# A change to a kernel

A Trainium2 kernel in raw Bass for eight cores. Each change is traced through the code before it is run; then its result is given, and at the end why.

## The inputs

From the reference program:

~~~python
D_MODEL = 1024
BATCH = 16
SEQ = 2048
DEPTH = 1
NSA_HEADS = 8
NSA_KV_HEADS = 2
NSA_GROUP = NSA_HEADS // NSA_KV_HEADS
HEAD_DIM = 64
CMP_BLOCK = 32
CMP_STRIDE = 16
CMP_HIDDEN = 256
SEL_BLOCK = 64
SEL_TOPK = 8
WINDOW = 256
WIN_QBLOCK = 128
FORCE_SCORE = 1.0e4
RET_HEADS = 4
RET_QK_DIM = 64
RET_V_DIM = 128
RET_CHUNK = 128
D_FF = 4 * D_MODEL
ROPE_THETA = 10000.0
EPS = 1e-6
NEG_INF = -1.0e30
NSA_Q_DIM = NSA_HEADS * HEAD_DIM
NSA_KV_DIM = NSA_KV_HEADS * HEAD_DIM
NSA_GATE_DIM = 3 * NSA_HEADS
RET_QK_WIDTH = RET_HEADS * RET_QK_DIM
RET_V_WIDTH = RET_HEADS * RET_V_DIM
MIX_WIDTH = NSA_Q_DIM + RET_V_WIDTH
IN_SIZES = [NSA_Q_DIM, NSA_KV_DIM, NSA_KV_DIM, NSA_KV_DIM, NSA_KV_DIM, NSA_KV_DIM, NSA_KV_DIM,
            NSA_GATE_DIM, RET_QK_WIDTH, RET_QK_WIDTH, RET_V_WIDTH, RET_V_WIDTH]
IN_WIDTH = sum(IN_SIZES)
def setup_inputs(seed: int = 0) -> dict:
    key = jax.random.key(seed)
    ks = jax.random.split(key, 16)
    nrm = lambda k, shape, s: jax.random.normal(k, shape, jnp.float32) * s
    L = DEPTH
    return {
        "x": nrm(ks[0], (BATCH, SEQ, D_MODEL), 1.0),
        "ln1_w": 1.0 + nrm(ks[1], (L, D_MODEL), 0.02),
        "w_in": nrm(ks[2], (L, D_MODEL, IN_WIDTH), D_MODEL ** -0.5),
        "q_norm_w": 1.0 + nrm(ks[3], (L, HEAD_DIM), 0.02),
        "k_norm_w": 1.0 + nrm(ks[4], (L, 3, HEAD_DIM), 0.02),
        "cmp_pe_k": nrm(ks[5], (L, CMP_BLOCK, HEAD_DIM), 0.02),
        "cmp_pe_v": nrm(ks[6], (L, CMP_BLOCK, HEAD_DIM), 0.02),
        "cmp_wk1": nrm(ks[7], (L, CMP_BLOCK * HEAD_DIM, CMP_HIDDEN), (CMP_BLOCK * HEAD_DIM) ** -0.5),
        "cmp_wk2": nrm(ks[8], (L, CMP_HIDDEN, HEAD_DIM), CMP_HIDDEN ** -0.5),
        "cmp_wv1": nrm(ks[9], (L, CMP_BLOCK * HEAD_DIM, CMP_HIDDEN), (CMP_BLOCK * HEAD_DIM) ** -0.5),
        "cmp_wv2": nrm(ks[10], (L, CMP_HIDDEN, HEAD_DIM), CMP_HIDDEN ** -0.5),
        "ret_norm_w": 1.0 + nrm(ks[11], (L, RET_HEADS, RET_V_DIM), 0.02),
        "w_out": nrm(ks[12], (L, MIX_WIDTH, D_MODEL), MIX_WIDTH ** -0.5),
        "ln2_w": 1.0 + nrm(ks[13], (L, D_MODEL), 0.02),
        "w_up": nrm(ks[14], (L, D_MODEL, D_FF), D_MODEL ** -0.5),
        "w_down": nrm(ks[15], (L, D_FF, D_MODEL), D_FF ** -0.5),
    }
~~~

## The kernel

This version passes the check below. Parts that the changes do not touch are left out, as marked.

~~~python
from contextlib import ExitStack
import numpy as np
import concourse.bass as bass
import concourse.mybir as mybir
from concourse.bass_utils import run_bass_kernel_spmd
F32 = mybir.dt.float32
BF16 = mybir.dt.bfloat16
ALU = mybir.AluOpType
AF = mybir.ActivationFunctionType
NEG = -30000.0
S = 2048
D = 1024
CH = 512
NCH_FULL = S // CH
EPS = 1e-6
def _consts():
    c = {}
    c["c_ident"] = np.eye(128, dtype=np.float32)
    R = np.zeros((64, 64), np.float32)
    for m in range(32):
        R[m, m + 32] = -1.0
        R[m + 32, m] = 1.0
    rt = np.zeros((128, 128), np.float32)
# ... lines 24 to 44 left out
    E = np.zeros((32, S), np.float32)
# ... lines 46 to 59 left out
    bias = np.where(forced, 1.0e4, np.where(valid, 0.0, -1.0)).astype(np.float32)
    c["c_selbias"] = np.ascontiguousarray(bias.reshape(16, 128, 32).transpose(1, 0, 2))
    H = 4
# ... lines 63 to 77 left out
def build(NB=2, NCH=NCH_FULL, consts=None):
    nc = bass.Bass("TRN2", target_bir_lowering=False)
    gamma_c = consts["_gamma_c"]
    NT = NB * NCH
    def din(name, shape):
        return nc.dram_tensor(name, list(shape), F32, kind="ExternalInput").ap()
    x_d = din("x", [NB, S, D])
    w_in_d = din("w_in", [D, 2840])
# ... lines 86 to 92 left out
    lnw1_d = din("ln1_t", [128, 8])
    lnw2_d = din("ln2_t", [128, 8])
    qkw_d = din("qkw_t", [128, 4])
    pek_d = din("pek_t", [128, 16])
    pev_d = din("pev_t", [128, 16])
    retw_d = din("retw", [1, 512])
    cd = {k: din(k, v.shape) for k, v in consts.items() if not k.startswith("_")}
    out_d = nc.dram_tensor("out", [NB, S, D], F32, kind="ExternalOutput").ap()
    pe, act, dve, pool, sp = nc.tensor, nc.scalar, nc.vector, nc.gpsimd, nc.sync
    with ExitStack() as es:
        def sb(name, shape, dt=F32):
            return es.enter_context(nc.sbuf_tensor("sb_" + name, list(shape), dt))[:]
        ident = sb("ident", [128, 128], BF16)
        rt = sb("rt", [128, 128], BF16)
        onesb = sb("onesb", [128, 128], BF16)
        cos = sb("cos", [128, S], F32)
        sin = sb("sin", [128, S], F32)
        cmpmask = sb("cmpmask", [128, S], BF16)
# ... lines 111 to 117 left out
        lnw1 = sb("lnw1", [128, 8], F32)
        lnw2 = sb("lnw2", [128, 8], F32)
        qkw = sb("qkw", [128, 4], F32)
        pek = sb("pek", [128, 16], BF16)
        pev = sb("pev", [128, 16], BF16)
# ... lines 123 to 126 left out
        epsb = sb("epsb", [128, 1], F32)
        biasH = sb("biasH", [128, 4], F32)
# ... lines 129 to 139 left out
        xh = sb("xh", [128, 4, D], F32)
        tokb = sb("tokb", [128, 4, D], BF16)
        T8 = [sb(f"T8_{i}", [128, 8, CH], BF16) for i in range(2)]
        QT = sb("QT", [96, 8, CH], BF16)
# ... lines 144 to 150 left out
        ss = sb("ss", [128, 8 * NT], F32)
        rstd = sb("rstd", [128, 8 * NT], F32)
# ... lines 153 to 160 left out
        PT = [sb(f"PT{i}", [128, CH], BF16) for i in range(4)]
        HT = sb("HT", [128, 2, 64], BF16)
# ... lines 163 to 175 left out
        stv = sb("stv", [128, 4], F32)
        actT = [sb(f"actT{i}", [128, 4, CH], BF16) for i in range(2)]
        relu_t = sb("relu_t", [128, CH], F32)
        WS = [sb(f"WS{i}", [128, 4096], BF16) for i in range(4)]
        bank = [es.enter_context(nc.psum_tensor(f"pb{i}", [128, 512], F32))[:] for i in range(8)]
        bankh = [b.bitcast(BF16) for b in bank]
        names = ["const_in", "const_sw", "dve_init", "x_in", "xs_in", "x_out",
                 "pe_ln", "pe_proj", "pe_cmp", "pe_score", "pe_pv", "pe_ret", "pe_wout", "pe_up", "pe_down",
                 "act_ln", "act_proj", "act_cmp", "act_exp", "act_mask", "act_ret", "act_mix", "act_up",
                 "dve_ln", "dve_proj", "dve_cmp", "dve_branch", "dve_topk", "dve_ret", "dve_res",
                 "ws_in0", "ws_in1", "ws_in2", "ws_in3"]
        sems = {nm: es.enter_context(nc.semaphore(nm)) for nm in names}
        count = dict.fromkeys(names, 0)
        tok = {}
        def up(name, by=1):
            count[name] += by
            return sems[name], by
        def at(name):
            return sems[name], count[name]
        keys = ["CK0", "CV0"]
        for n in range(NT):
            keys += [(n, k) for k in ("S0", "S1", "S2", "S3", "S4", "S5", "CK", "CV", "O0", "O1")]
            for fc in range(8):
                keys += [(n, "U", fc), (n, "D", fc)]
        item = {k: i for i, k in enumerate(keys)}
        def wslot(key, pattern, **kw):
            return WS[item[key] % 4].rearrange(pattern, **kw)
        evac = [None] * 8
        turn = {"A": 0, "B": 0}
        def ring(which):
            turn[which] += 1
            return (turn[which] - 1) % 5 if which == "A" else 5 + (turn[which] - 1) % 3
        NTASK = 11
        KEY = ["S0"] * 4 + ["S1"] + ["S2"] * 2 + ["S3"] * 4
        COL = [0, 128, 256, 384, 0, 0, 256, 0, 128, 256, 384]
        WCOL = [0] * 4 + [1, 2, 3] + [None] * 4
        def rope_dst(n, i):
            t0 = (n % NCH) * CH
            if i < 4:
# ... lines 215 to 223 left out
            return (r[:, 2 * j, :], 0), (r[:, 2 * j + 1, :], 64)
        def attention_order(n):
            ci = n % NCH
            pieces = [("ret", n, s, p) for s in range(4) for p in range(9)][::-1]
# ... lines 228 to 256 left out
        def order():
            yield ("load",)
            yield ("init",)
            yield ("biasH", 0)
            yield ("wfree", "CK0")
            yield ("biasH", 1)
            yield ("wfree", "CV0")
            for n in range(NT):
                yield ("xload", n)
                yield ("tail", n)
                if n == 0:
                    for t in range(4):
                        yield ("ln", 0, "x", t)
                    for t in range(4):
                        yield ("T", 0, "x", t)
                for k in range(NTASK + 2):
                    yield ("proj", n, k)
                    if k == 4:
                        yield ("vc", n)
# ... lines 276 to 289 left out
                    yield ("rg", n, t)
                yield ("wfree", (n, "S5"))
                for kv in range(2):
                    yield ("cmp1", n, kv)
                    yield ("wfree", (n, "CK" if kv == 0 else "CV"))
                    yield ("cmp2", n, kv)
                yield ("cmp3", n)
# ... lines 297 to 329 left out
        def pe_program():
            for st in order():
                kind = st[0]
                if kind == "init":
                    pe.wait_ge(*tok["const", 0])
                    pe.wait_ge(*tok["const", 1])
                    pe.wait_ge(*tok["init"])
                elif kind == "biasH":
                    kv = st[1]
                    b = kv
                    pek_or_v = pev if kv else pek
                    w1 = wslot(keys[kv], "p (i m) -> p i m", i=16)
                    pe.wait_ge(*tok["w", keys[kv]])
                    for mh in range(2):
                        for i in range(16):
                            mm = pe.matmul(bank[kv][:, mh:mh + 1], w1[:, i, mh * 128:(mh + 1) * 128],
                                           pek_or_v[:, i:i + 1], start=i == 0, stop=i == 15, skip_group_check=True)
                    mm.then_inc(*up("pe_cmp"))
                    tok["bias", kv] = tok["wlast", keys[kv]] = at("pe_cmp")
                elif kind == "T":
                    _, n, what, t = st
                    for half in range(2):
                        b = ring("A")
                        pe.wait_ge(*tok["rows", n, what, t])
                        if what == "m":
                            pe.wait_ge(*tok["ret_out", n, t])
# ... lines 356 to 442 left out
                    mm.then_inc(*up("pe_proj"))
                    tok["rg", n, t] = b, at("pe_proj")
                    tok["wlast", (n, "S5")] = at("pe_proj")
                elif kind == "cmp1":
                    _, n, kv = st
                    key = (n, "CV" if kv else "CK")
                    src = vcw if kv else kcw
                    w1 = wslot(key, "p (i m) -> p i m", i=16)
                    pe.wait_ge(*tok["w", key])
                    pe.wait_ge(*tok["vc_rows" if kv else "kc_rows", n])
                    for mh in range(2):
                        b = ring("A")
                        pe.wait_ge(*evac[b])
                        for i in range(16):
                            mm = pe.matmul(bank[b][:, 0:64].rearrange("p (g c) -> p g c", g=2),
                                           w1[:, i, mh * 128:(mh + 1) * 128], src[:, :, 2 * i:2 * i + 512:16],
                                           start=i == 0, stop=i == 15, skip_group_check=True)
                        mm.then_inc(*up("pe_cmp"))
                        tok["hid", n, kv, mh] = b, at("pe_cmp")
                    tok["wlast", key] = at("pe_cmp")
                elif kind == "cmp2":
# ... lines 464 to 466 left out
                    for g in range(2):
                        b = ring("A")
                        pe.wait_ge(*evac[b])
                        for mh in range(2):
                            mm = pe.matmul(bank[b][0:64, 0:32], w2[:, mh, :], HT[:, mh, g * 32:(g + 1) * 32],
                                           start=mh == 0, stop=mh == 1, skip_group_check=True)
                        mm.then_inc(*up("pe_cmp"))
                        tok["kvcmp", n, kv, g] = b, at("pe_cmp")
                elif kind == "cmp3":
# ... lines 476 to 652 left out
        def act_program():
            slots = 0
            for st in order():
                kind = st[0]
                if kind == "init":
                    act.wait_ge(*tok["const", 0])
                    act.wait_ge(*tok["const", 1])
                    act.wait_ge(*tok["init"])
                elif kind == "ln":
                    _, n, what, t = st
                    col = 8 * n + (4 if what == "h" else 0) + t
# ... lines 664 to 666 left out
                    elif n > 0:
                        act.wait_ge(*tok["xs", n, t])
                    else:
                        act.wait_ge(*tok["x", n])
                    if ("rows_read", t) in tok:
                        act.wait_ge(*tok["rows_read", t])
                    act.activation(tokb[:, t, :], src, AF.Square,
                                   accum_out=ss[:, col:col + 1]).then_inc(*up("act_ln"))
                    act.wait_ge(*at("act_ln"))
                    act.activation(rstd[:, col:col + 1], ss[:, col:col + 1], AF.Sqrt, bias=epsb,
                                   scale=1.0 / D).then_inc(*up("act_ln"))
                    tok["sd", n, what, t] = at("act_ln")
                elif kind == "T" and st[2] == "m":
                    _, n, what, t = st
                    for half in range(2):
# ... lines 682 to 703 left out
                elif kind == "rope_norm":
                    _, n, j = st
                    if 0 <= j < NTASK and WCOL[j] is not None:
# ... lines 707 to 709 left out
                        if j >= 2 or n > 0:
                            act.wait_ge(*(tok["qn", n, j - 2] if j >= 2 else tok["qn", n - 1, 6]))
                        act.activation(rs, bank[b], AF.Ln, bias=epsb).then_inc(*up("act_proj"))
                        evac[b] = at("act_proj")
                        act.wait_ge(*at("act_proj"))
                        act.activation(rs, rs, AF.Exp, scale=-0.5).then_inc(*up("act_proj"))
                        tok["rs", n, j] = at("act_proj")
                    elif 0 <= j < NTASK:
# ... lines 718 to 740 left out
                    evac[b] = tok["rgs", n] = at("act_proj")
                elif kind == "cmp1":
                    _, n, kv = st
                    for mh in range(2):
                        b, ready = tok["hid", n, kv, mh]
                        act.wait_ge(*ready)
                        if n == 0 and kv == 0 and mh == 0:
                            act.wait_ge(*tok["biasH"])
                        act.activation(HT[:, mh, :], bank[b][:, 0:64], AF.Silu,
                                       bias=biasH[:, kv * 2 + mh:kv * 2 + mh + 1]).then_inc(*up("act_cmp"))
                        evac[b] = tok["hidT", n, kv] = at("act_cmp")
                elif kind in ("c_score", "w_score", "s_score"):
# ... lines 753 to 756 left out
                    if ("PT_read", slot) in tok:
                        act.wait_ge(*tok["PT_read", slot])
                    act.activation(PT[slot][:, lo:hi], bank[b][:, lo:hi], AF.Exp, scale=0.125).then_inc(*up("act_exp"))
                    evac[b] = tok["exp", st[1:], kind[0]] = at("act_exp")
                    tok["PT", st[1:], kind[0]] = slot, lo, hi
# ... lines 762 to 769 left out
                elif kind == "ret":
                    _, n, s, p = st
                    if p == 2:
# ... lines 773 to 779 left out
                        for hr in range(4):
                            a = act.activation(ysq[:, hr, :], bank[b][:, hr * 128:(hr + 1) * 128], AF.Square,
                                               accum_out=st1[:, n, s, 4 + hr:5 + hr])
                        a.then_inc(*up("act_ret"))
                        evac[b] = tok["stats", n, s] = at("act_ret")
                    elif p == 5:
                        act.wait_ge(*tok["var", n, s])
                        act.activation(stv, stv, AF.Sqrt, bias=epsb).then_inc(*up("act_ret"))
                        tok["ysd", n, s] = at("act_ret")
                        act.wait_ge(*tok["state", n, s])
                        act.activation(state_bf, state, AF.Copy).then_inc(*up("act_ret"))
                        tok["state_bf", n + (s == 3), (s + 1) % 4] = at("act_ret")
                    elif p == 7:
                        act.wait_ge(*tok["yscale", n, s])
                        act.wait_ge(*tok["stats", n, s])
                        for hr in range(4):
                            a = act.activation(ysb[s % 2][:, hr, :], ysb[s % 2][:, hr, :], AF.Identity,
                                               bias=st2[:, hr:hr + 1], scale=stv[:, hr:hr + 1])
                        a.then_inc(*up("act_ret"))
                        tok["ynorm", n, s] = at("act_ret")
                elif kind == "mix":
# ... lines 801 to 818 left out
        def dve_program():
            chains = 0
            for st in order():
                kind = st[0]
                if kind == "load":
# ... lines 824 to 830 left out
                    dve.memset(ss, 0.0)
                    dve.memset(st1, 0.0).then_inc(*up("dve_init"))
                    tok["init"] = at("dve_init")
                    evac[:] = [tok["init"]] * 8
                elif kind == "init":
                    dve.wait_ge(*tok["const", 0])
                    dve.wait_ge(*tok["const", 1])
                    dve.wait_ge(*tok["init"])
                elif kind == "biasH":
                    kv = st[1]
                    dve.wait_ge(*tok["bias", kv])
                    dve.tensor_copy(biasH[:, kv * 2:kv * 2 + 2], bank[kv][:, 0:2]).then_inc(*up("dve_cmp"))
                    evac[kv] = tok["biasH"] = at("dve_cmp")
                elif kind == "tail":
                    _, n = st
                    if n % NCH == 0:
# ... lines 847 to 859 left out
                elif kind == "ln":
                    _, n, what, t = st
                    col = 8 * n + (4 if what == "h" else 0) + t
                    src = xs if what == "x" and n > 0 else xh[:, t, :]
                    dve.wait_ge(*tok["sd", n, what, t])
                    dve.reciprocal(rstd[:, col:col + 1], rstd[:, col:col + 1]).then_inc(*up("dve_ln"))
                    dve.wait_ge(*at("dve_ln"))
                    dve.tensor_scalar(tokb[:, t, :], src, rstd[:, col:col + 1], None, ALU.mult).then_inc(*up("dve_ln"))
                    tok["rows", n, what, t] = at("dve_ln")
                elif kind == "T" and st[2] != "m":
                    _, n, what, t = st
                    lnw, dst = (lnw1, T8[0]) if what == "x" else (lnw2, T8[1])
                    for half in range(2):
                        b, ready = tok["T", n, what, t, half]
                        dve.wait_ge(*ready)
                        dve.tensor_tensor(dst[:, half * 4:(half + 1) * 4, t * 128:(t + 1) * 128],
                                          bankh[b][:, 0:512].rearrange("p (j q) -> p j q", j=4),
                                          lnw[:, half * 4:(half + 1) * 4].unsqueeze(2).broadcast_to([128, 4, 128]),
                                          ALU.mult).then_inc(*up("dve_ln"))
                        evac[b] = tok["feat", n, what, t] = at("dve_ln")
                elif kind == "rope_norm":
# ... lines 881 to 887 left out
                elif kind == "rope":
                    _, n, i = st
                    if 0 <= i < NTASK:
# ... lines 891 to 897 left out
                        dve.wait_ge(*ready)
                        dve.tensor_tensor(v, bank[b], sin[:, t0:t0 + CH], ALU.mult).then_inc(*up("dve_proj"))
                        evac[b] = at("dve_proj")
                        dve.wait_ge(*at("dve_proj"))
# ... lines 902 to 913 left out
                        tok["roped", n, i] = at("dve_proj")
                        if i == 4:
                            tok["kc_rows", n] = at("dve_proj")
                elif kind == "cmp2":
                    _, n, kv = st
                    c0 = 32 * (n % NCH) - 1
                    dst = vcmpT if kv else kcmpT
                    for g in range(2):
# ... lines 922 to 925 left out
                        else:
                            a = dve.tensor_copy(dst[:, g, c0:c0 + 32], bank[b][0:64, 0:32])
                        a.then_inc(*up("dve_cmp"))
                        evac[b] = tok["vcmpT" if kv else "kcmp", n, g] = at("dve_cmp")
                elif kind == "cmp3":
                    _, n = st
                    for g in range(2):
                        b, ready = tok["vcmp", n, g]
                        dve.wait_ge(*ready)
                        dve.tensor_copy(vcmp_aug[:, g, 0:64], bankh[b][:, 0:64]).then_inc(*up("dve_cmp"))
                        evac[b] = tok["vcmp_aug", n, g] = at("dve_cmp")
                elif kind == "branch":
# ... lines 938 to 949 left out
                    dve.wait_ge(*at("dve_branch"))
                    dve.reciprocal(rdi[x], rd[x]).then_inc(*up("dve_branch"))
                    dve.wait_ge(*at("dve_branch"))
                    dve.tensor_tensor(ff[x], rdi[x], gate, ALU.mult).then_inc(*up("dve_branch"))
# ... lines 954 to 986 left out
                elif kind == "ret":
                    _, n, s, p = st
                    y = ysb[s % 2]
                    if p == 0:
                        b, ready = tok["kzT", n, s]
                        dve.wait_ge(*ready)
                        dve.tensor_tensor(kz, bankh[b][:, 0:256].rearrange("p (h d) -> p h d", h=4),
                                          zeta8.unsqueeze(2).broadcast_to([128, 4, 64]), ALU.mult).then_inc(*up("dve_ret"))
                        evac[b] = tok["kz", n, s] = at("dve_ret")
                    elif p == 1:
                        for hr in range(4):
                            b, ready = tok["inner", n, s, hr]
                            dve.wait_ge(*ready)
                            dve.tensor_tensor(innb[hr], bank[b][:, 0:128], dmatp[:, hr, :],
                                              ALU.mult).then_inc(*up("dve_ret"))
                            evac[b] = tok["innb", n, s] = at("dve_ret")
                    elif p == 3:
                        dve.wait_ge(*tok["stats", n, s])
                        dve.tensor_scalar(stm, st1[:, n, s, 0:4], 1.0 / 128, None, ALU.mult).then_inc(*up("dve_ret"))
                        dve.wait_ge(*at("dve_ret"))
                        dve.tensor_tensor(stv, stm, stm, ALU.mult).then_inc(*up("dve_ret"))
                        dve.wait_ge(*at("dve_ret"))
                        dve.scalar_tensor_tensor(stv, st1[:, n, s, 4:8], 1.0 / 128, stv, ALU.mult,
                                                 ALU.subtract).then_inc(*up("dve_ret"))
                        tok["var", n, s] = at("dve_ret")
                    elif p == 4:
# ... lines 1013 to 1015 left out
                        for hr in range(4):
                            a = dve.scalar_tensor_tensor(state[:, hr, :], state[:, hr, :], gamma_c[hr],
                                                         bank[b][0:64, hr * 128:(hr + 1) * 128], ALU.mult, ALU.add)
                        a.then_inc(*up("dve_ret"))
                        evac[b] = tok["state", n, s] = at("dve_ret")
                    elif p == 6:
                        dve.wait_ge(*tok["ysd", n, s])
                        dve.reciprocal(stv, stv).then_inc(*up("dve_ret"))
                        dve.wait_ge(*at("dve_ret"))
                        dve.scalar_tensor_tensor(st2, stm, -1.0, stv, ALU.mult, ALU.mult).then_inc(*up("dve_ret"))
                        tok["yscale", n, s] = at("dve_ret")
                    elif p == 8:
                        dve.wait_ge(*tok["ynorm", n, s])
                        dve.wait_ge(*tok["rgs", n])
                        dve.tensor_tensor(y, y, retw.rearrange("p (h v) -> p h v", h=4),
                                          ALU.mult).then_inc(*up("dve_ret"))
                        dve.wait_ge(*at("dve_ret"))
                        dve.tensor_tensor(tokb[:, s, 512:1024].rearrange("p (h v) -> p h v", h=4), y,
                                          rgs[:, s, :].rearrange("p (h v) -> p h v", h=4),
                                          ALU.mult).then_inc(*up("dve_ret"))
                        tok["ret_out", n, s] = tok["ysb_read", s % 2] = at("dve_ret")
                elif kind == "wout":
                    _, n, t = st
                    if t == 0:
                        dve.wait_ge(*tok["x", n])
                    for nh in range(2):
                        b, ready = tok["wout", n, t, nh]
                        dst = xh[:, t, nh * 512:(nh + 1) * 512]
                        dve.wait_ge(*ready)
                        dve.tensor_tensor(dst, dst, bank[b], ALU.add).then_inc(*up("dve_res"))
                        evac[b] = tok["res", n, t] = tok["added", t, nh] = at("dve_res")
                elif kind == "down":
# ... lines 1048 to 1051 left out
                    dve.wait_ge(*tok["added", t, nh])
                    dve.tensor_tensor(dst, dst, bank[b], ALU.add).then_inc(*up("dve_res"))
                    evac[b] = tok["added", t, nh] = tok["done", n] = at("dve_res")
                yield
        def cols(w, a, b):
            return w[:, a:b].rearrange("(kc p) n -> p kc n", p=128)
        def pool_program():
            def load(i):
                key = keys[i]
                slot = WS[i % 4]
                name = f"ws_in{i % 4}"
                kind = key[1] if isinstance(key, tuple) else key[:2]
                w8 = slot.rearrange("p (kc n) -> p kc n", kc=8)
                if kind == "S1":
                    pool.dma_start(w8[:, :, 0:256], cols(w_in_d, 512, 768)).then_inc(*up(name, 16))
                elif kind in ("S0", "S2", "S3", "S4", "S5"):
                    c0 = {"S0": 0, "S2": 768, "S3": 1304, "S4": 1816, "S5": 2328}[kind]
                    pool.dma_start(w8, cols(w_in_d, c0, c0 + 512)).then_inc(*up(name, 16))
                elif kind in ("CK", "CV"):
                    wd = wk1_d if kind == "CK" else wv1_d
                    pool.dma_start(slot.rearrange("p (i m) -> p i m", i=16),
                                   wd.rearrange("(i p) m -> p i m", p=128)).then_inc(*up(name, 16))
                elif kind in ("O0", "O1"):
                    c0 = 512 * int(kind[1])
                    pool.dma_start(w8, cols(w_out_d, c0, c0 + 512)).then_inc(*up(name, 16))
                elif kind == "U":
                    c0 = key[2] * 512
                    pool.dma_start(w8, cols(w_up_d, c0, c0 + 512)).then_inc(*up(name, 16))
                else:
                    c0 = key[2] * 512
                    pool.dma_start(slot.rearrange("p (fs n) -> p fs n", fs=4),
                                   w_down_d[c0:c0 + 512, :].rearrange("(fs p) n -> p fs n", p=128)
                                   ).then_inc(*up(name, 16))
                tok["w", key] = at(name)
            for st in order():
                kind = st[0]
                if kind == "load":
                    for dst, key in ((ident, "c_ident"), (rt, "c_rt"), (onesb, "c_ones"), (cmpmask, "c_cmpmask"),
                                     (trile, "c_trile"), (trigt, "c_trigt"), (ovl, "c_ovl")):
                        pool.dma_start(dst, cd[key]).then_inc(*up("const_sw", 16))
                    for g in range(2):
                        pool.dma_start(ksT[64:96, g, :], cd["c_E"]).then_inc(*up("const_sw", 16))
                    pool.dma_start(pek, pek_d).then_inc(*up("const_sw", 16))
                    pool.dma_start(pev, pev_d).then_inc(*up("const_sw", 16))
                    pool.dma_start(wg, cols(w_in_d, 1280, 1304)).then_inc(*up("const_sw", 16))
                    pool.dma_start(wk2, wk2_d.rearrange("(mh p) d -> p mh d", p=128)).then_inc(*up("const_sw", 16))
                    pool.dma_start(wv2, wv2_d.rearrange("(mh p) d -> p mh d", p=128)).then_inc(*up("const_sw", 16))
                    tok["const", 0] = at("const_sw")
                    for i in range(4):
                        load(i)
                elif kind == "wfree":
                    i = item[st[1]] + 4
                    if i < len(keys):
                        pool.wait_ge(*tok["wlast", st[1]])
                        load(i)
                yield
        def sp_program():
            for st in order():
                kind = st[0]
                if kind == "load":
                    for dst, src in ((cos, cd["c_cos"]), (sin, cd["c_sin"]), (selbias, cd["c_selbias"]),
                                     (dmatp, cd["c_dmatp"]), (zeta8, cd["c_zeta8"]), (xit, cd["c_xi"]),
                                     (lnw1, lnw1_d), (lnw2, lnw2_d), (qkw, qkw_d),
                                     (retw, retw_d.broadcast_to([128, 512]))):
                        sp.dma_start(dst, src).then_inc(*up("const_in", 16))
                    tok["const", 1] = at("const_in")
                elif kind == "xload":
                    _, n = st
                    t0 = (n % NCH) * CH
                    if n > 0:
                        sp.wait_ge(*tok["stored", n - 1])
                    sp.dma_start(xh, x_d[n // NCH, t0:t0 + CH, :].rearrange("(t p) d -> p t d", p=128)
                                 ).then_inc(*up("x_in", 16))
                    tok["x", n] = at("x_in")
                elif kind == "xs":
                    _, n, t = st
                    r0 = (n % NCH) * CH + t * 128
                    sp.wait_ge(*(tok["rows", n, "x", t - 1] if t else tok["ret_out", n - 1, 3]))
                    sp.dma_start(xs, x_d[n // NCH, r0:r0 + 128, :]).then_inc(*up("xs_in", 16))
                    tok["xs", n, t] = at("xs_in")
                elif kind == "store":
                    _, n = st
                    t0 = (n % NCH) * CH
                    sp.wait_ge(*tok["done", n])
                    sp.dma_start(out_d[n // NCH, t0:t0 + CH, :].rearrange("(t p) d -> p t d", p=128), xh
                                 ).then_inc(*up("x_out", 16))
                    tok["stored", n] = at("x_out")
                elif kind == "end":
                    sp.wait_ge(*at("x_out"))
                yield
        programs = [pe_program(), act_program(), dve_program(), pool_program(), sp_program()]
# ... lines 1143 to 1146 left out
_CONSTS = None
def _host_inputs(inputs, NB, cores):
    global _CONSTS
    if _CONSTS is None:
        _CONSTS = _consts()
# ... lines 1152 to 1166 left out
    qkw = np.stack([qn, kn[0], kn[1], kn[2]], axis=1)
# ... lines 1168 to 1178 left out
def kernel(**inputs):
    global _CONSTS
    if _CONSTS is None:
        _CONSTS = _consts()
    n = 8
    NB = 2
    nc = build(NB=NB, NCH=NCH_FULL, consts=_CONSTS)
    maps = _host_inputs(inputs, NB, n)
    res = run_bass_kernel_spmd(nc, maps, core_ids=list(range(n)))
    out = np.concatenate([r["out"] for r in res.results], axis=0)
    return out.astype(np.float32)
~~~

## The check

Each version is built for the chip and then run in the instruction-level simulator with its race detector on. The run must end, and the outputs must be finite and agree with the reference within bounds. A version can fail by a data race, a semaphore race, a deadlock, NaN or inf, wrong values, a read of memory that it has not written, or a refusal by the build. The simulator fills memory that was never written with NaN and refuses most reads of bytes that still belong to an earlier tile.

## Change 1, to the kernel above

~~~diff
--- before.py
+++ after.py
@@ -97,6 +97,7 @@
     pev_d = din("pev_t", [128, 16])
     retw_d = din("retw", [1, 512])
     cd = {k: din(k, v.shape) for k, v in consts.items() if not k.startswith("_")}
+    kept_d = nc.dram_tensor("kept", [26, 128, 4096], BF16, kind="Internal").ap()
     out_d = nc.dram_tensor("out", [NB, S, D], F32, kind="ExternalOutput").ap()
     pe, act, dve, pool, sp = nc.tensor, nc.scalar, nc.vector, nc.gpsimd, nc.sync
     with ExitStack() as es:
@@ -179,11 +180,12 @@
         WS = [sb(f"WS{i}", [128, 4096], BF16) for i in range(4)]
         bank = [es.enter_context(nc.psum_tensor(f"pb{i}", [128, 512], F32))[:] for i in range(8)]
         bankh = [b.bitcast(BF16) for b in bank]
-        names = ["const_in", "const_sw", "dve_init", "x_in", "xs_in", "x_out",
+        names = ["const_in", "const_sw", "dve_init", "ident_in", "lnw1_in", "x_in0", "x_in1", "x_in2", "x_in3", "xs_in", "x_out",
                  "pe_ln", "pe_proj", "pe_cmp", "pe_score", "pe_pv", "pe_ret", "pe_wout", "pe_up", "pe_down",
                  "act_ln", "act_proj", "act_cmp", "act_exp", "act_mask", "act_ret", "act_mix", "act_up",
                  "dve_ln", "dve_proj", "dve_cmp", "dve_branch", "dve_topk", "dve_ret", "dve_res",
-                 "ws_in0", "ws_in1", "ws_in2", "ws_in3"]
+                 "ws_in0", "ws_in1", "ws_in2", "ws_in3", "kept_in0", "kept_in1", "kept_in2", "kept_in3",
+                 "kept_out0", "kept_out1", "kept_out2", "kept_out3"]
         sems = {nm: es.enter_context(nc.semaphore(nm)) for nm in names}
         count = dict.fromkeys(names, 0)
         tok = {}
@@ -192,14 +194,17 @@
             return sems[name], by
         def at(name):
             return sems[name], count[name]
-        keys = ["CK0", "CV0"]
+        keys = []
         for n in range(NT):
             keys += [(n, k) for k in ("S0", "S1", "S2", "S3", "S4", "S5", "CK", "CV", "O0", "O1")]
             for fc in range(8):
                 keys += [(n, "U", fc), (n, "D", fc)]
         item = {k: i for i, k in enumerate(keys)}
+        PER = 26
+        def width(i):
+            return 2048 if keys[i][1] == "S1" else 4096
         def wslot(key, pattern, **kw):
-            return WS[item[key] % 4].rearrange(pattern, **kw)
+            return WS[item[key] % 4][:, 0:width(item[key])].rearrange(pattern, **kw)
         evac = [None] * 8
         turn = {"A": 0, "B": 0}
         def ring(which):
@@ -257,10 +262,6 @@
         def order():
             yield ("load",)
             yield ("init",)
-            yield ("biasH", 0)
-            yield ("wfree", "CK0")
-            yield ("biasH", 1)
-            yield ("wfree", "CV0")
             for n in range(NT):
                 yield ("xload", n)
                 yield ("tail", n)
@@ -269,6 +270,7 @@
                         yield ("ln", 0, "x", t)
                     for t in range(4):
                         yield ("T", 0, "x", t)
+                    yield ("consts",)
                 for k in range(NTASK + 2):
                     yield ("proj", n, k)
                     if k == 4:
@@ -290,6 +292,8 @@
                     yield ("rg", n, t)
                 yield ("wfree", (n, "S5"))
                 for kv in range(2):
+                    if n == 0:
+                        yield ("bias", kv)
                     yield ("cmp1", n, kv)
                     yield ("wfree", (n, "CK" if kv == 0 else "CV"))
                     yield ("cmp2", n, kv)
@@ -331,21 +335,11 @@
             for st in order():
                 kind = st[0]
                 if kind == "init":
+                    pe.wait_ge(*tok["ident"])
+                    pe.wait_ge(*tok["init"])
+                elif kind == "consts":
                     pe.wait_ge(*tok["const", 0])
                     pe.wait_ge(*tok["const", 1])
-                    pe.wait_ge(*tok["init"])
-                elif kind == "biasH":
-                    kv = st[1]
-                    b = kv
-                    pek_or_v = pev if kv else pek
-                    w1 = wslot(keys[kv], "p (i m) -> p i m", i=16)
-                    pe.wait_ge(*tok["w", keys[kv]])
-                    for mh in range(2):
-                        for i in range(16):
-                            mm = pe.matmul(bank[kv][:, mh:mh + 1], w1[:, i, mh * 128:(mh + 1) * 128],
-                                           pek_or_v[:, i:i + 1], start=i == 0, stop=i == 15, skip_group_check=True)
-                    mm.then_inc(*up("pe_cmp"))
-                    tok["bias", kv] = tok["wlast", keys[kv]] = at("pe_cmp")
                 elif kind == "T":
                     _, n, what, t = st
                     for half in range(2):
@@ -443,6 +437,20 @@
                     mm.then_inc(*up("pe_proj"))
                     tok["rg", n, t] = b, at("pe_proj")
                     tok["wlast", (n, "S5")] = at("pe_proj")
+                elif kind == "bias":
+                    kv = st[1]
+                    key = (0, "CV" if kv else "CK")
+                    w1 = wslot(key, "p (i m) -> p i m", i=16)
+                    b = ring("A")
+                    pe.wait_ge(*tok["w", key])
+                    pe.wait_ge(*evac[b])
+                    for mh in range(2):
+                        for i in range(16):
+                            mm = pe.matmul(bank[b][:, mh:mh + 1], w1[:, i, mh * 128:(mh + 1) * 128],
+                                           (pev if kv else pek)[:, i:i + 1], start=i == 0, stop=i == 15,
+                                           skip_group_check=True)
+                    mm.then_inc(*up("pe_cmp"))
+                    tok["bias", kv] = b, at("pe_cmp")
                 elif kind == "cmp1":
                     _, n, kv = st
                     key = (n, "CV" if kv else "CK")
@@ -655,9 +663,10 @@
             for st in order():
                 kind = st[0]
                 if kind == "init":
+                    act.wait_ge(*tok["init"])
+                elif kind == "consts":
                     act.wait_ge(*tok["const", 0])
                     act.wait_ge(*tok["const", 1])
-                    act.wait_ge(*tok["init"])
                 elif kind == "ln":
                     _, n, what, t = st
                     col = 8 * n + (4 if what == "h" else 0) + t
@@ -667,15 +676,18 @@
                     elif n > 0:
                         act.wait_ge(*tok["xs", n, t])
                     else:
-                        act.wait_ge(*tok["x", n])
+                        act.wait_ge(*tok["x", n, t])
                     if ("rows_read", t) in tok:
                         act.wait_ge(*tok["rows_read", t])
                     act.activation(tokb[:, t, :], src, AF.Square,
                                    accum_out=ss[:, col:col + 1]).then_inc(*up("act_ln"))
                     act.wait_ge(*at("act_ln"))
-                    act.activation(rstd[:, col:col + 1], ss[:, col:col + 1], AF.Sqrt, bias=epsb,
+                    act.activation(rstd[:, col:col + 1], ss[:, col:col + 1], AF.Ln, bias=epsb,
                                    scale=1.0 / D).then_inc(*up("act_ln"))
-                    tok["sd", n, what, t] = at("act_ln")
+                    act.wait_ge(*at("act_ln"))
+                    act.activation(rstd[:, col:col + 1], rstd[:, col:col + 1], AF.Exp,
+                                   scale=-0.5).then_inc(*up("act_ln"))
+                    tok["rs1", n, what, t] = at("act_ln")
                 elif kind == "T" and st[2] == "m":
                     _, n, what, t = st
                     for half in range(2):
@@ -741,11 +753,11 @@
                     evac[b] = tok["rgs", n] = at("act_proj")
                 elif kind == "cmp1":
                     _, n, kv = st
+                    if n == 0:
+                        act.wait_ge(*tok["biasH", kv])
                     for mh in range(2):
                         b, ready = tok["hid", n, kv, mh]
                         act.wait_ge(*ready)
-                        if n == 0 and kv == 0 and mh == 0:
-                            act.wait_ge(*tok["biasH"])
                         act.activation(HT[:, mh, :], bank[b][:, 0:64], AF.Silu,
                                        bias=biasH[:, kv * 2 + mh:kv * 2 + mh + 1]).then_inc(*up("act_cmp"))
                         evac[b] = tok["hidT", n, kv] = at("act_cmp")
@@ -784,7 +796,9 @@
                         evac[b] = tok["stats", n, s] = at("act_ret")
                     elif p == 5:
                         act.wait_ge(*tok["var", n, s])
-                        act.activation(stv, stv, AF.Sqrt, bias=epsb).then_inc(*up("act_ret"))
+                        act.activation(stv, stv, AF.Ln, bias=epsb).then_inc(*up("act_ret"))
+                        act.wait_ge(*at("act_ret"))
+                        act.activation(stv, stv, AF.Exp, scale=-0.5).then_inc(*up("act_ret"))
                         tok["ysd", n, s] = at("act_ret")
                         act.wait_ge(*tok["state", n, s])
                         act.activation(state_bf, state, AF.Copy).then_inc(*up("act_ret"))
@@ -833,14 +847,11 @@
                     tok["init"] = at("dve_init")
                     evac[:] = [tok["init"]] * 8
                 elif kind == "init":
+                    dve.wait_ge(*tok["init"])
+                    dve.wait_ge(*tok["lnw1"])
+                elif kind == "consts":
                     dve.wait_ge(*tok["const", 0])
                     dve.wait_ge(*tok["const", 1])
-                    dve.wait_ge(*tok["init"])
-                elif kind == "biasH":
-                    kv = st[1]
-                    dve.wait_ge(*tok["bias", kv])
-                    dve.tensor_copy(biasH[:, kv * 2:kv * 2 + 2], bank[kv][:, 0:2]).then_inc(*up("dve_cmp"))
-                    evac[kv] = tok["biasH"] = at("dve_cmp")
                 elif kind == "tail":
                     _, n = st
                     if n % NCH == 0:
@@ -861,9 +872,7 @@
                     _, n, what, t = st
                     col = 8 * n + (4 if what == "h" else 0) + t
                     src = xs if what == "x" and n > 0 else xh[:, t, :]
-                    dve.wait_ge(*tok["sd", n, what, t])
-                    dve.reciprocal(rstd[:, col:col + 1], rstd[:, col:col + 1]).then_inc(*up("dve_ln"))
-                    dve.wait_ge(*at("dve_ln"))
+                    dve.wait_ge(*tok["rs1", n, what, t])
                     dve.tensor_scalar(tokb[:, t, :], src, rstd[:, col:col + 1], None, ALU.mult).then_inc(*up("dve_ln"))
                     tok["rows", n, what, t] = at("dve_ln")
                 elif kind == "T" and st[2] != "m":
@@ -914,6 +923,12 @@
                         tok["roped", n, i] = at("dve_proj")
                         if i == 4:
                             tok["kc_rows", n] = at("dve_proj")
+                elif kind == "bias":
+                    kv = st[1]
+                    b, ready = tok["bias", kv]
+                    dve.wait_ge(*ready)
+                    dve.tensor_copy(biasH[:, kv * 2:kv * 2 + 2], bank[b][:, 0:2]).then_inc(*up("dve_cmp"))
+                    evac[b] = tok["biasH", kv] = at("dve_cmp")
                 elif kind == "cmp2":
                     _, n, kv = st
                     c0 = 32 * (n % NCH) - 1
@@ -1020,8 +1035,6 @@
                         evac[b] = tok["state", n, s] = at("dve_ret")
                     elif p == 6:
                         dve.wait_ge(*tok["ysd", n, s])
-                        dve.reciprocal(stv, stv).then_inc(*up("dve_ret"))
-                        dve.wait_ge(*at("dve_ret"))
                         dve.scalar_tensor_tensor(st2, stm, -1.0, stv, ALU.mult, ALU.mult).then_inc(*up("dve_ret"))
                         tok["yscale", n, s] = at("dve_ret")
                     elif p == 8:
@@ -1036,8 +1049,7 @@
                         tok["ret_out", n, s] = tok["ysb_read", s % 2] = at("dve_ret")
                 elif kind == "wout":
                     _, n, t = st
-                    if t == 0:
-                        dve.wait_ge(*tok["x", n])
+                    dve.wait_ge(*tok["x", n, t])
                     for nh in range(2):
                         b, ready = tok["wout", n, t, nh]
                         dst = xh[:, t, nh * 512:(nh + 1) * 512]
@@ -1063,7 +1075,7 @@
                 kind = key[1] if isinstance(key, tuple) else key[:2]
                 w8 = slot.rearrange("p (kc n) -> p kc n", kc=8)
                 if kind == "S1":
-                    pool.dma_start(w8[:, :, 0:256], cols(w_in_d, 512, 768)).then_inc(*up(name, 16))
+                    pool.dma_start(wslot(key, "p (kc n) -> p kc n", kc=8), cols(w_in_d, 512, 768)).then_inc(*up(name, 16))
                 elif kind in ("S0", "S2", "S3", "S4", "S5"):
                     c0 = {"S0": 0, "S2": 768, "S3": 1304, "S4": 1816, "S5": 2328}[kind]
                     pool.dma_start(w8, cols(w_in_d, c0, c0 + 512)).then_inc(*up(name, 16))
@@ -1086,7 +1098,10 @@
             for st in order():
                 kind = st[0]
                 if kind == "load":
-                    for dst, key in ((ident, "c_ident"), (rt, "c_rt"), (onesb, "c_ones"), (cmpmask, "c_cmpmask"),
+                    pool.dma_start(ident, cd["c_ident"]).then_inc(*up("ident_in", 16))
+                    tok["ident"] = at("ident_in")
+                    load(0)
+                    for dst, key in ((rt, "c_rt"), (onesb, "c_ones"), (cmpmask, "c_cmpmask"),
                                      (trile, "c_trile"), (trigt, "c_trigt"), (ovl, "c_ovl")):
                         pool.dma_start(dst, cd[key]).then_inc(*up("const_sw", 16))
                     for g in range(2):
@@ -1097,38 +1112,64 @@
                     pool.dma_start(wk2, wk2_d.rearrange("(mh p) d -> p mh d", p=128)).then_inc(*up("const_sw", 16))
                     pool.dma_start(wv2, wv2_d.rearrange("(mh p) d -> p mh d", p=128)).then_inc(*up("const_sw", 16))
                     tok["const", 0] = at("const_sw")
-                    for i in range(4):
+                    for i in range(1, 4):
                         load(i)
                 elif kind == "wfree":
                     i = item[st[1]] + 4
-                    if i < len(keys):
+                    if i < PER:
                         pool.wait_ge(*tok["wlast", st[1]])
+                        pool.wait_ge(*tok["kept", i - 4])
                         load(i)
                 yield
         def sp_program():
+            def xload(n):
+                for t in range(4):
+                    r0 = (n % NCH) * CH + t * 128
+                    sp.dma_start(xh[:, t, :], x_d[n // NCH, r0:r0 + 128, :]).then_inc(*up(f"x_in{t}", 16))
+                    tok["x", n, t] = at(f"x_in{t}")
+            def keep(j):
+                sp.wait_ge(*tok["w", keys[j]])
+                sp.dma_start(kept_d[j, :, 0:width(j)], WS[j % 4][:, 0:width(j)]).then_inc(*up(f"kept_out{j % 4}", 16))
+                tok["kept", j] = at(f"kept_out{j % 4}")
             for st in order():
                 kind = st[0]
                 if kind == "load":
+                    sp.dma_start(lnw1, lnw1_d).then_inc(*up("lnw1_in", 16))
+                    tok["lnw1"] = at("lnw1_in")
+                    xload(0)
                     for dst, src in ((cos, cd["c_cos"]), (sin, cd["c_sin"]), (selbias, cd["c_selbias"]),
                                      (dmatp, cd["c_dmatp"]), (zeta8, cd["c_zeta8"]), (xit, cd["c_xi"]),
-                                     (lnw1, lnw1_d), (lnw2, lnw2_d), (qkw, qkw_d),
+                                     (lnw2, lnw2_d), (qkw, qkw_d),
                                      (retw, retw_d.broadcast_to([128, 512]))):
                         sp.dma_start(dst, src).then_inc(*up("const_in", 16))
                     tok["const", 1] = at("const_in")
+                elif kind == "consts":
+                    for j in range(2):
+                        keep(j)
                 elif kind == "xload":
                     _, n = st
-                    t0 = (n % NCH) * CH
                     if n > 0:
                         sp.wait_ge(*tok["stored", n - 1])
-                    sp.dma_start(xh, x_d[n // NCH, t0:t0 + CH, :].rearrange("(t p) d -> p t d", p=128)
-                                 ).then_inc(*up("x_in", 16))
-                    tok["x", n] = at("x_in")
+                        xload(n)
                 elif kind == "xs":
                     _, n, t = st
                     r0 = (n % NCH) * CH + t * 128
                     sp.wait_ge(*(tok["rows", n, "x", t - 1] if t else tok["ret_out", n - 1, 3]))
                     sp.dma_start(xs, x_d[n // NCH, r0:r0 + 128, :]).then_inc(*up("xs_in", 16))
                     tok["xs", n, t] = at("xs_in")
+                elif kind == "wfree":
+                    j = item[st[1]] + 2
+                    if j < PER:
+                        keep(j)
+                    i = item[st[1]] + 4
+                    j = i % PER
+                    if PER <= i < len(keys):
+                        sp.wait_ge(*tok["wlast", st[1]])
+                        sp.wait_ge(*tok["kept", j])
+                        if i - 4 < PER:
+                            sp.wait_ge(*tok["kept", i - 4])
+                        sp.dma_start(WS[i % 4][:, 0:width(i)], kept_d[j, :, 0:width(i)]).then_inc(*up(f"kept_in{i % 4}", 16))
+                        tok["w", keys[i]] = at(f"kept_in{i % 4}")
                 elif kind == "store":
                     _, n = st
                     t0 = (n % NCH) * CH
~~~

### Trace

1. The diff, in order.
 - `kept_d`: new internal DRAM tensor [26, 128, 4096], bf16.
 - Semaphores: `x_in` is split in four; `ident_in`, `lnw1_in`, `kept_in0..3` and `kept_out0..3` are new.
 - `keys` loses CK0/CV0; `width` gives S1 2048 columns; `wslot` slices to that width.
 - `order`: the two early bias steps go; `consts` comes after the first T steps; `bias` precedes `cmp1` for n = 0.
 - PE: constant waits are split; the bias matmuls take a ring bank.
 - ACT: Sqrt becomes Ln then Exp on `rstd` and `stv`; waits are on `x[n,t]` and `biasH[kv]`.
 - DVE: reciprocals go; the bias copy moves; `wout` waits per t.
 - Pool: `ident` and item 0 load first; weight loads stop at item 25.
 - SP: x loads by row tile, weights copied to `kept_d`, and reloads from it for items 26 and up.

2. Numbering. One n gives 10 + 16 = 26 keys, which matches PER and `kept_d`. Item 26 is (1,S0), j = 0, slot 26 % 4 = 2, while item 0 was in slot 0. The reload writes `WS[i % 4]` and `wslot` reads `WS[item % 4]`, so the changed slot is consistent. Item 27 is (1,S1), whose width is again 2048, as for j = 1.

3. S1 layout. Its load now goes through `wslot(key, "p (kc n) -> p kc n", kc=8)`, giving n = 256, matching columns 512:768 of `w_in`. The stride per kc falls from 512 to 256. The PE lines that read S1 are left out; readers through `wslot` get the same stride. The copy of columns 0:2048 covers every byte written.

4. First trips of the save. At `consts` SP runs `keep(0)` and `keep(1)`, each waiting on `tok["w", keys[j]]` from the load step. At `wfree` item 0 Pool waits on wlast 0 and kept 0, then loads item 4 into slot 0. Could this overwrite slot 0 during the copy? `pool.wait_ge(*tok["kept", i - 4])` waits for the copy's full 16. SP then runs `keep(2)`, whose load was issued at the start. At item 2, Pool needs kept 2, recorded at `wfree` 0, so the token exists.

5. Middle and last trips. At item 10, Pool loads 14 after kept 10 (recorded at item 8), and SP keeps 12, loaded at item 8. At item 21 Pool loads 25. At item 22, SP keeps 24, then i = 26: it waits on wlast 22, kept 0 and kept 22 before writing slot 2. At item 25, i = 29 and kept 25 comes from item 23. At item 26, i = 30, j = 4, and `i - 4 < PER` is false: that slot's content came from DRAM and needs only wlast. The last four items give i ≥ `len(keys)` and load nothing. The middle of `order` is left out; if U and D are freed alternately out of item order, each step still needs, besides `kept j`, only the item two or four places before.

6. DRAM ordering. Does a reload read `kept_d[j]` before it has landed? The Trainium skill's page DMA: Bandwidth & Descriptors says a shared queue does not order a dependent DMA and that the full completion semaphore does. `sp.wait_ge(*tok["kept", j])` supplies that. Both sides are bf16, so no cast reaches SP, where the same page would forbid it.

7. Counts on shared semaphores. `kept_out0` serves j = 0, 4, ..., 24. `keep(4)` waits for w 4, which Pool loaded after kept 0 reached 16; so increments for j = 0 end before those for j = 4 begin. `kept_in2` serves items 26, 30 and on: item 30 is loaded after wlast 26, and PE's work on item 26 follows its wait on w 26. `ws_in0` is likewise separated by both PE and SP. `x_in0..3` get their second increment only after `stored`, which follows `done` and DVE's wait on `x[n,t]` in every `wout`.

8. Deadlock. SP now blocks on weights between x loads and stores. Each wait names a token recorded at an earlier step, or earlier in the same step. No engine waits on something later in `order`, so added blocking makes delay but no cycle.

9. Early start. Before `consts`, PE needs `ident`: `pe.wait_ge(*tok["ident"])`. DVE needs `lnw1`: waited at `init`. ACT's Ln reads `epsb`; its write is in left-out lines around DVE's load step, and ACT still waits on `init`. `xload(0)` records `tok["x", 0, t]` in the load step, before ACT's `ln`. DVE's read of `xh` follows `rs1`, which follows ACT's x wait. DVE's `tail` now runs before the constant waits; its body is left out, so whether it touches a constant cannot be read.
 Rope, masks, `qkw` and bias come after all three engines' `consts` waits.

10. Bias. For kv = 0 PE takes ring bank b, waits on w for CK (item 6, loaded at `wfree` S2) and `evac[b]`, and runs columns 0 and 1 one after the other. Does column 1's start destroy column 0? The Trainium skill's PSUM page says that the flag clears bits, not data, and column 0's group is finished. DVE copies after the last matmul and sets `evac[b]`. Then `cmp1` takes two banks and `cmp2` two, so bias 1 returns to the same bank of five, with `evac` already the copy's token. `wlast` for CK is set later, in `cmp1`, so the slot is not freed between. ACT's `act.wait_ge(*tok["biasH", kv])` covers each pair of columns.

11. Arithmetic. exp(-0.5·ln(ss/D + eps)) is the old 1/sqrt(ss/D + eps). ACT waits on its own semaphore between Square, Ln and Exp, so each read of `rstd` follows its write. For `stv`, DVE forms var, ACT runs Ln and Exp with a wait between, and `ysd` is taken after Exp. DVE then makes `st2`; ACT at p = 7 reads both after `yscale`. The next s overwrites `stv` at p = 3 only after p = 8 waited on `ynorm` in the s-sequence. Could Ln see a negative? The variance plus 1e-6 was the Sqrt's input too. The ScalarE page gives exp an error of some hundred ULP, small beside bf16 rows.

12. Other reads of the old names. `tok["sd"]`, `tok["x", n]` and `tok["biasH"]` have no printed use after the change. SBUF does not grow.

13. Forecast. Nothing printed leads to a failure. The riskiest new access is SP's overwriting of slots 2, 3, 0 and 1 for items 26 to 29 from DRAM, closed by the waits on `wlast`, `kept j` and `kept i - 4`. What remains open is the unseen `tail` body and PE's S1 reads. A pass is expected.

Verdict before the run: it passes the check (chance of passing: 83 in 100).

### Result

The version passed the check. It also gave the right result on a Trainium2 chip.

## Why change 1 passed

A near version read memory that it had not written, or went out of bounds:

~~~text
RuntimeError: Attempt to read data for sbuf tensor sb_WS1 (id: 95) accessed memory that's partially uninitialized
~~~

From that version to this one:

~~~diff
--- before.py
+++ after.py
@@ -202,6 +202,8 @@
         item = {k: i for i, k in enumerate(keys)}
         PER = 26
+        def width(i):
+            return 2048 if keys[i][1] == "S1" else 4096
         def wslot(key, pattern, **kw):
-            return WS[item[key] % 4].rearrange(pattern, **kw)
+            return WS[item[key] % 4][:, 0:width(item[key])].rearrange(pattern, **kw)
         evac = [None] * 8
         turn = {"A": 0, "B": 0}
@@ -1074,5 +1076,5 @@
                 w8 = slot.rearrange("p (kc n) -> p kc n", kc=8)
                 if kind == "S1":
-                    pool.dma_start(w8[:, :, 0:256], cols(w_in_d, 512, 768)).then_inc(*up(name, 16))
+                    pool.dma_start(wslot(key, "p (kc n) -> p kc n", kc=8), cols(w_in_d, 512, 768)).then_inc(*up(name, 16))
                 elif kind in ("S0", "S2", "S3", "S4", "S5"):
                     c0 = {"S0": 0, "S2": 768, "S3": 1304, "S4": 1816, "S5": 2328}[kind]
@@ -1128,5 +1130,5 @@
             def keep(j):
                 sp.wait_ge(*tok["w", keys[j]])
-                sp.dma_start(kept_d[j], WS[j % 4]).then_inc(*up(f"kept_out{j % 4}", 16))
+                sp.dma_start(kept_d[j, :, 0:width(j)], WS[j % 4][:, 0:width(j)]).then_inc(*up(f"kept_out{j % 4}", 16))
                 tok["kept", j] = at(f"kept_out{j % 4}")
             for st in order():
@@ -1167,5 +1169,5 @@
                         if i - 4 < PER:
                             sp.wait_ge(*tok["kept", i - 4])
-                        sp.dma_start(WS[i % 4], kept_d[j]).then_inc(*up(f"kept_in{i % 4}", 16))
+                        sp.dma_start(WS[i % 4][:, 0:width(i)], kept_d[j, :, 0:width(i)]).then_inc(*up(f"kept_in{i % 4}", 16))
                         tok["w", keys[i]] = at(f"kept_in{i % 4}")
                 elif kind == "store":
~~~

The easiest place to break is the saving of S1. `keys` now starts with S0, so S1 is item 1 and is the first load into `WS[1]`. In the passing version `width` gives S1 2048 columns, and the load goes through `wslot(key, "p (kc n) -> p kc n", kc=8)`. That makes 8 blocks of 256 columns, packed into 0:2048. `keep(1)` copies `WS[j % 4][:, 0:width(j)]`, so every column it reads was written, and its wait on `tok["w", keys[j]]` places the read after the load.

The near version loaded `w8[:, :, 0:256]`, which fills 256 of every 512 columns, and then ran `sp.dma_start(kept_d[j], WS[j % 4])` over all 4096. Half of those columns had never been written. The message names `sb_WS1` as partially uninitialized. It does not name the instruction, but `keep(1)` is the likely reader, since it is the first read of that whole slot. The rule comes from the check's statement and the message: a copy's read, as in `keep(1)`, must touch only written bytes.

The reload uses the same width on both sides, so it never reads the unwritten tail of `kept_d[1]`. How the near version would behave on a chip was not run.

The trace in hindsight. The forecast was right. Step 3 decided it, though it argued one way only: "The copy of columns 0:2048 covers every byte written" shows that nothing is lost. The check turned on the converse, that every byte copied was written; 8 × 256 = 2048 gives both. Step 13 ranked the slot overwrites as the riskiest access and did not name the partial fill. Steps 3, 5, 9 and 11 rested in part on left-out lines: PE's S1 reads, the U and D frees, the body of `tail`, and the piece order. The result closes these doubts for this build.

To carry over. When a change starts to copy a whole buffer that used to be read only in part, check that the first load into that buffer writes every column the copy reads, not only that the copy covers what was loaded.
